# A change to a kernel

A Trainium2 kernel in raw Bass. Each change is traced through the code before it is run; then its result is given, and at the end why.

## The inputs

From the reference program:

~~~python
D_MODEL = 1024
BATCH = 1
SEQ = 1024
DEPTH = 1
DEC_BATCH = 8
DEC_SEQ = 8
PAST_LEN = 8192
PAGE_SIZE = 128
HEAD_DIM = 64
N_RET_HEADS = 8
N_ATT_HEADS = 8
RET_WIDTH = N_RET_HEADS * HEAD_DIM
ATT_WIDTH = N_ATT_HEADS * HEAD_DIM
MIX_WIDTH = RET_WIDTH + ATT_WIDTH
W_IN_COLS = 4 * RET_WIDTH + 3 * ATT_WIDTH
RET_CHUNK = 128
DIL_PATTERNS = ((128, 1), (512, 4), (2048, 16))
MAX_WINDOW = 2048
ATT_BLOCK = 128
N_BUCKETS = 32
MAX_DISTANCE = 2048
ROPE_BASE = 10000.0
D_FF = -(-8 * D_MODEL // (3 * 256)) * 256
NORM_EPS = 1e-6
GN_EPS = 1e-5
kernel_name = 'hymba_retention_dilated_swa_decoder_step'
_drawn_inputs = setup_inputs
def setup_inputs(seed: int = 0) -> dict:
    key = jax.random.key(seed)
    ks = jax.random.split(key, 20)
    f32 = jnp.float32
    L = min(MAX_WINDOW, PAST_LEN)
    nrm = lambda k, shape, s: jax.random.normal(k, shape, f32) * s
    gain = lambda k, shape: 1.0 + 0.05 * jax.random.normal(k, shape, f32)
    return {
        'x_prompt': nrm(ks[0], (BATCH, SEQ, D_MODEL), 1.0),
        'x_sample': nrm(ks[1], (DEC_BATCH, DEC_SEQ, D_MODEL), 1.0),
        'state_ret': nrm(ks[2], (DEPTH, DEC_BATCH, N_RET_HEADS, HEAD_DIM, HEAD_DIM), 1.0),
        'cache_k_win': nrm(ks[3], (DEPTH, DEC_BATCH, L, N_ATT_HEADS, HEAD_DIM), 1.0),
        'cache_v_win': nrm(ks[4], (DEPTH, DEC_BATCH, L, N_ATT_HEADS, HEAD_DIM), 1.0),
        'rel_bias': nrm(ks[5], (N_BUCKETS, N_ATT_HEADS), 0.5),
        'w_in': nrm(ks[6], (DEPTH, D_MODEL, W_IN_COLS), D_MODEL ** -0.5),
        'g_ret': gain(ks[7], (DEPTH, N_RET_HEADS, HEAD_DIM)),
        'w_out': nrm(ks[8], (DEPTH, MIX_WIDTH, D_MODEL), MIX_WIDTH ** -0.5),
        'g_pre_mix': gain(ks[9], (DEPTH, D_MODEL)),
        'g_post_mix': gain(ks[10], (DEPTH, D_MODEL)),
        'g_pre_ffn': gain(ks[11], (DEPTH, D_MODEL)),
        'g_post_ffn': gain(ks[12], (DEPTH, D_MODEL)),
        'w_gu': nrm(ks[13], (DEPTH, D_MODEL, 2 * D_FF), D_MODEL ** -0.5),
        'w_down': nrm(ks[14], (DEPTH, D_FF, D_MODEL), D_FF ** -0.5),
    }
def setup_inputs(seed=0):
    import zlib
    import numpy as np
    out = dict(_drawn_inputs(seed))
    spreads = {}
    factors = {}
    for name, (base, spread) in spreads.items():
        noise = np.random.default_rng([zlib.crc32(name.encode()), seed]).standard_normal(out[name].shape)
        drawn = base * np.exp(spread * noise) if base else spread * noise
        out[name] = __import__('jax').numpy.asarray(drawn.astype(out[name].dtype))
    for name, factor in factors.items():
        out[name] = (out[name] * factor).astype(out[name].dtype)
    return out
~~~

## The kernel

This version passes the check below. Parts that the changes do not touch are left out, as marked.

~~~python
import numpy as np
from contextlib import ExitStack
import concourse.bass as bass
from concourse import mybir
F32 = mybir.dt.float32
F32R = mybir.dt.float32r
ALU = mybir.AluOpType
ACT = mybir.ActivationFunctionType
AXX = mybir.AxisListType.X
D_MODEL, SEQ, DEC_B, DEC_T, PAST = 1024, 1024, 8, 8, 8192
HD, NH, NPAIR = 64, 8, 4
WID = NH * HD
# ... lines 13 to 15 left out
NS = DEC_B * DEC_T
NTOK = SEQ + NS
KT = D_MODEL // 128
PT = SEQ // 128
TT = PT + 1
# ... lines 21 to 23 left out
WIDE, REST, STILES = 8, 1536, 11
# ... lines 25 to 42 left out
def shape_constants():
# ... lines 44 to 54 left out
    lg = np.log1p(-np.exp2(-5.0 - np.arange(NH))).astype(f64)
# ... lines 56 to 69 left out
    c["c_bmask"] = (n[:, None] // DEC_T == np.arange(DEC_B)[None]).astype(np.float32)
# ... lines 71 to 81 left out
    c["c_whose"] = np.repeat(np.eye(3, dtype=np.float32), N_BUCKETS + 1, 0)
    return {k: np.ascontiguousarray(v) for k, v in c.items()}
def copy_windows(eng, A, kept, row, n):
    flat = lambda name: A[name][0].rearrange("b l h d -> b (l h d)")
    for new, old in (("ks_sample", "cache_k_win"), ("vs_sample", "cache_v_win")):
        eng.dma_start(flat(new)[:, bass.ds(row * WID, n * WID)],
# ... lines 88 to 93 stand in the diff
    return t + 2
def known(t, value):
    return isinstance(t, int) and t == value
TAB_ROWS = 128
ORDER = (2, 0, 1, 3, 4, 5, 6)
ROTATED, GATED, SCALED = (1, 2), 3, 4
RING_Z = 4
class RetentionInputs:
    NAMES = (("gain_q", "c_gain_q"), ("gain_k", "c_gain_k"), ("mask", "c_mask"), ("mask_s", "c_mask_s"),
             ("final", "c_final"), ("last_s", "c_last_s"), ("chunk_s", "c_chunk_s"), ("bmask", "c_bmask"))
    def __init__(self, nc, ctx, A):
        sb = lambda n, s: ctx.enter_context(nc.sbuf_tensor(n, s, F32))
        self.A, self.base = A, nc.sbuf_base
        self.zr = [sb(f"zr{t}", [128, 4, NH, HD]) for t in range(2)]
# ... lines 108 to 121 left out
def in_projection(nc, A, z, h_hi, h_lo, ident, kept, tab_row, tab, ret):
    GROUPS = ZC // WID
    HK = KT // 2
# ... lines 125 to 131 left out
    with ExitStack() as ctx:
        sb = lambda n, s, d=F32: ctx.enter_context(nc.sbuf_tensor(n, s, d))
        ps = lambda n, s: ctx.enter_context(nc.psum_tensor(n, s, F32))
        sem = lambda n: nc.alloc_semaphore("p1_" + n)
        w_raw = sb("w_raw", [128, 2, HK, WID])
        w_hi, w_lo = sb("w_hi", [128, 2, KT, WID], F32R), sb("w_lo", [128, 2, KT, WID], F32R)
# ... lines 138 to 140 left out
        rel, dist = sb("rel_row", [N_BUCKETS + 1, NH]), sb("dist_row", [N_BUCKETS + 1, TABW])
        row = sb("row", [NH, TABW])
        THIRD = TABW // 3
        g_rows, gT = sb("g_rows", [KT, 128]), sb("gT", [128, KT])
# ... lines 145 to 147 left out
        part, turned_part = sb("part", [128, 2, NH, HD]), sb("turned_part", [128, 2, NH, HD])
        t_ps = [ps(f"t_ps{i}", [128, HK, 128]) for i in range(2)]
# ... lines 150 to 169 left out
        with nc.Block() as block:
            @block.sync
            def _(sp):
# ... lines 173 to 187 left out
                sp.dma_start(ident[:, :], A["c_ident"]).then_inc(i_landed, 16)
# ... lines 189 to 225 left out
                sp.wait_ge(tab_stored, 16 * NH)
            @block.gpsimd
            def _(pool):
# ... lines 229 to 263 left out
            def _(act):
# ... lines 265 to 268 left out
                def split_weights(k, q):
# ... lines 270 to 272 left out
                    act.copy(w_hi[:, k % 2, HK * q:HK * q + HK, :], w_raw[:, q]).then_inc(w_hi_ready, 1)
# ... lines 274 to 301 left out
                for t in range(TT):
                    n = tile_rows(t)
                    for q in range(2):
                        act.wait_ge(hg_ready, 2 * t + q + 1)
                        act.copy(h_hi[:, HK * q:HK * q + HK, high_at(t)], hg[:, q, :, 0:n]).then_inc(hi_ready, 1)
# ... lines 307 to 324 left out
            def _(dve):
# ... lines 326 to 338 left out
                def rotate(k, t):
# ... lines 340 to 353 left out
                    for a, b in ((0, 32), (32, 0)):
                        mm = dve.scalar_tensor_tensor(turned_part[o, n % 2, :, a:a + 32], x[:, :, b:b + 32], rstd,
                                                      ret.rope[o, t, 1, a:a + 32].unsqueeze(1).broadcast_to([rows, NH, 32]),
# ... lines 357 to 360 left out
                dve.tensor_copy(gT[:, :], t_ps[1][:, 0, 0:KT]).then_inc(g_ready, 1)
                dve.wait_ge(g_ready, 1)
                for t in range(TT):
                    n = tile_rows(t)
                    for q in range(2):
# ... lines 366 to 368 left out
                        dve.tensor_tensor(hg[:, q, :, 0:n], t_ps[q][:, :, 0:n],
# ... lines 370 to 382 left out
                for n in range(3):
                    dve.wait_ge(row_done, n + 1)
                    dve.tensor_copy(row[:, n * THIRD:(n + 1) * THIRD], row_ps[0:NH, n, 0:THIRD]).then_inc(row_ready, 1)
# ... lines 386 to 395 left out
            def _(pe):
                def turn(t):
                    n = tile_rows(t)
                    pe.wait_ge(x_landed[t % 2], 16 * (t // 2 + 1))
                    for q in range(2):
                        if t >= 1:
                            pe.wait_ge(hg_ready, 2 * t + q - 1)
                        for k in range(HK):
                            col = (HK * q + k) * 128
                            mm = pe.transpose(t_ps[q][:, k, 0:n], xt[t % 2][own(t), col:col + 128], ident[own(t), own(t)])
                        mm.then_inc(turned, 1)
                def project(c, par, t):
                    if not isinstance(c, int) or c > 0 or t >= 3:
                        pe.wait_ge(z_evac, TT * c + t - 2)
                    terms = ((h_hi, w_hi), (h_hi, w_lo), (h_lo, w_hi))[:3 if t < PT else 2]
                    first, last = (0, 0), (KT - 1, len(terms) - 1)
                    for k in range(KT):
# ... lines 413 to 416 left out
                def first_pass(t, n):
                    x, w = ((h_hi, w_hi), (h_lo, w_hi), (h_hi, w_lo))[n]
                    for k in range(KT):
# ... lines 420 to 423 left out
                        mm = pe.matmul(z_ps[t][:, :], x[:, k, t * 128:t * 128 + 128], w[:, 0, k, :],
                                       start=(k, n) == (0, 0), stop=(k, n) == (KT - 1, 2))
# ... lines 426 to 429 left out
                pe.transpose(t_ps[1][:, 0, 0:KT], g_rows[:, :], ident[0:KT, 0:KT]).then_inc(g_turned, 1)
# ... lines 431 to 443 left out
                for n in range(3):
                    pe.matmul(row_ps[0:NH, n, 0:THIRD], rel[:, :], dist[:, n * THIRD:(n + 1) * THIRD],
                              start=True, stop=True).then_inc(row_done, 1)
                with pe.Fori(0, (GROUPS - 1) // 2) as i:
                    for par in (1, 0):
                        c = 2 * i + 2 - par
# ... lines 450 to 455 stand in the diff
    K, KEYS = N_BUCKETS + 1, STILES * 128
    rows = staticmethod(lambda g: 66 if g == 2 else 99)
    def __init__(self, nc, ctx, A, tab, bias_p, bias_s):
        sb = lambda n, s, d=F32: ctx.enter_context(nc.sbuf_tensor(n, s, d))
        sem = lambda n: nc.alloc_semaphore("p0_" + n)
        self.A, self.tab, self.bias_p, self.bias_s = A, tab, bias_p, bias_s
        self.rel = sb("rel", [3 * self.K, NH])
# ... lines 463 to 465 left out
        self.ps = ctx.enter_context(nc.psum_tensor("table_ps", [128, 512], F32))
# ... lines 467 to 475 left out
    def load_bias(self, eng):
        for h in range(NH):
            eng.dma_start(self.bias_p[:, h, :], bass.AP(tensor=self.tab.tensor, offset=h * TAB_ROWS * TABW + 127,
                                                        ap=[[TABW - 1, 128], [1, SEQ]])).then_inc(self.bias_landed, 16)
    def finish(self, sp):
        sp.wait_ge(self.bias_landed, 16 * NH)
# ... lines 482 to 494 left out
    def build_samples(self, eng, copy, n, bank):
        eng.wait_ge(self.bias_done, n + 1)
        w = min(512, self.KEYS - 512 * n)
        copy(self.bias_s[:, 512 * n:512 * n + w], bank[:, 0:w]).then_inc(self.bias_ready, 1)
    def sample_products(self, pe, n, bank):
# ... lines 500 to 503 left out
        for g in range(3):
            k = self.rows(g)
            mm = pe.matmul(bank[:, 0:w], self.rel_t[0:k, g].rearrange("n p c r t -> n (p c r t)"),
                           self.dist_s[0:k, g, 512 * n:512 * n + w], start=(g == 0), stop=(g == 2))
        mm.then_inc(self.bias_done, 1)
def retention(nc, A, z, mix, ident, ret, state_p, tab, bias_p, bias_s, kept_on, stored, sout_ready, ahead):
    with ExitStack() as ctx:
        sb = lambda n, s, d=F32: ctx.enter_context(nc.sbuf_tensor(n, s, d))
        ps = lambda n, s: ctx.enter_context(nc.psum_tensor(n, s, F32))
        sem = lambda n: nc.alloc_semaphore("p2_" + n)
        ret.zr += [sb(f"zr{t}", [128, 4, NH, HD]) for t in range(2, TT)]
# ... lines 515 to 519 left out
        S = sb("S", [128, 2, NPAIR, 128])
        kd = sb("kd", [NS, NH, HD])
        oc, sq = sb("oc", [128, 2, NH, HD]), sb("sq", [128, NH, HD])
        stat, mhalf = sb("stat2", [128, TT, 5, NH]), sb("mhalf2", [128, NH])
        mixr, S_out, S_last = kept_on
        S_in = sb("S_in", [128, DEC_B, NPAIR, 128])
        qdm = sb("qdm", [128, NPAIR, DEC_B * NS])
        vm = nc.alloc_sbuf_tensor_at("vm", [NS, DEC_B, WID], F32, offset=ret.base)
        qk_ps = [ps(f"qk_ps{i}", [128, NPAIR, 128]) for i in range(2)]
        in_ps = [ps(f"in_ps{i}", [128, NPAIR, 128]) for i in range(2)]
        o_ps = [ps(f"o_ps{i}", [128, NH, HD]) for i in range(2)]
        su_ps = ps("su_ps", [128, NPAIR, 128])
        (state_landed, qk_turned, qkT_ready, inner_done, inT_ready, update_done, S_ready, last_ready, o_done, sum_ready,
         mean_ready, oc_ready, sq_ready, square_sum_ready, var_ready, rstd_ready, on_ready, mix_ready, cleared, qd_ready,
         kd_ready, vm_ready) = map(
            sem, ("state_landed", "qk_turned", "qkT_ready", "inner_done", "inT_ready", "update_done", "S_ready", "last_ready",
                  "o_done", "sum_ready", "mean_ready", "oc_ready", "sq_ready", "square_sum_ready", "var_ready", "rstd_ready",
                  "on_ready", "mix_ready", "cleared", "qd_ready", "kd_ready", "vm_ready"))
        *mix_stored, state_stored = stored
        sample_ps = (su_ps, *in_ps, o_ps[1])
        SAMPLE = PT
        tables = DistanceTables(nc, ctx, A, tab, bias_p, bias_s)
        table_ps = (tables.ps, *(bank.rearrange("c p n -> c (p n)") for bank in qk_ps))
        def head(t, a, h, n=1):
            return zr[t][0:tile_rows(t), a, h:h + n, :].rearrange("t h d -> t (h d)")
# ... lines 545 to 551 left out
        with nc.Block() as block:
            @block.sync
            def _(sp):
# ... lines 555 to 578 left out
            def _(pool):
# ... lines 580 to 601 left out
            def _(act):
# ... lines 603 to 609 left out
                def square(t):
                    rows = tile_rows(t)
                    act.wait_ge(oc_ready, t + 1)
# ... lines 613 to 625 left out
            def _(dve):
# ... lines 627 to 636 left out
                def sample_queries():
# ... lines 638 to 641 left out
                    dve.tensor_copy(own, qT[:, SAMPLE % 2, :, 0:NS].rearrange("p a (b t) -> p a b t", b=DEC_B)).then_inc(qd_ready, 1)
# ... lines 643 to 658 left out
                def centre(t):
                    rows = tile_rows(t)
                    dve.wait_ge(o_done, t + 1)
                    dve.tensor_reduce(stat[0:rows, t, 0, :], o_ps[t % 2][0:rows], AXX, ALU.add).then_inc(sum_ready, 1)
# ... lines 663 to 667 left out
                    dve.tensor_tensor(oc[0:rows, t % 2], o_ps[t % 2][0:rows], spread(stat[0:rows, t, 1, :], [rows, NH, HD]),
                                      ALU.add).then_inc(oc_ready, 1)
# ... lines 670 to 702 left out
                one_sequence(dve, slice(0, DEC_B // 2 + 1))
# ... lines 704 to 720 left out
            def _(pe):
                def turn(t):
# ... lines 723 to 726 left out
                    for g in range(2):
                        for p in range(NPAIR):
                            mm = pe.transpose(qk_ps[g][:, p, 0:rows], head(t, g, 2 * p, 2), ident[0:rows, 0:rows])
# ... lines 730 to 741 left out
                def update(t):
                    if t:
                        pe.wait_ge(S_ready, t)
                    for p in range(NPAIR):
                        mm = pe.matmul(su_ps[:, p, :], head(t, 1, 2 * p, 2), head(t, 2, 2 * p, 2), start=True, stop=True)
                    mm.then_inc(update_done, 1)
                def output(t):
                    pe.wait_ge(inT_ready, t + 1)
                    if t >= 2:
                        pe.wait_ge(oc_ready, t - 1)
                    for p in range(NPAIR):
                        if t:
                            pe.matmul(o_ps[t % 2][:, 2 * p:2 * p + 2, :].rearrange("t h d -> t (h d)"), qT[:, t % 2, p, :], S[:, t % 2, p, :],
                                      start=True, stop=False)
                        for r in range(2):
                            mm = pe.matmul(o_ps[t % 2][:, 2 * p + r, :], inT[:, r, p, :], head(t, 2, 2 * p + r),
# ... lines 758 to 774 left out
                pe.wait_ge(oc_ready, SAMPLE - 1)
                for p in range(NPAIR):
                    for b in range(DEC_B):
                        pe.matmul(o_ps[0][0:NS, 2 * p:2 * p + 2, :].rearrange("t h d -> t (h d)"),
                                  qdm[:, p, b * NS:b * NS + NS], S_in[:, b, p, :], start=(b == 0), stop=False)
                    for r in range(2):
                        mm = pe.matmul(o_ps[0][0:NS, 2 * p + r, :], inT[0:NS, r, p, 0:NS], head(SAMPLE, 2, 2 * p + r),
# ... lines 782 to 785 left out
                pe.wait_ge(last_ready, 2)
                pe.wait_ge(oc_ready, PT)
                for p in range(NPAIR):
                    for r in range(2):
                        mm = pe.matmul(by_sequence(p, r), kd[:, 2 * p + r, :], vm[:, :, HD * (2 * p + r):HD * (2 * p + r + 1)],
                                       start=True, stop=True)
                    mm.then_inc(update_done, 1)
# ... lines 793 to 798 stand in the diff
        eng.dma_start(dst[:, :, :], rows[:, :, bass.ds((4 + n) * WID + p * 128, 128)]).then_inc(qk_landed, 16)
class Region:
    def __init__(self, nc, lo, hi):
        self.nc, self.next, self.hi = nc, lo, hi
    def __call__(self, name, shape, dtype=F32):
        here = self.next
        self.next += 4 * int(np.prod(shape[1:]))
        assert self.next <= self.hi, name
        return self.nc.alloc_sbuf_tensor_at(name, shape, dtype, offset=here)
def prompt_attention(nc, A, z, mix_t, bias, ident, q_n, k_n, qk_landed, clear, ahead, second_keys, spare, retained, state_s, S_out, sout_ready):
    UNITS, LAST = NPAIR * PT, NPAIR * PT - 1
    RING, PER_PAIR = 3, 28
# ... lines 811 to 818 left out
    on_act = lambda n: n % RING == RING - 1
    act_count = lambda n: (n + 1) // RING
    dve_count = lambda n: n + 1 - (n + 1) // RING
    with ExitStack() as ctx:
        sb = lambda n, s, d=F32: ctx.enter_context(nc.sbuf_tensor(n, s, d))
        ps = lambda n, s: ctx.enter_context(nc.psum_tensor(n, s, F32))
        sem = lambda n: nc.alloc_semaphore("p3_" + n)
        S, O_T = spare("S3", [128, 2, 2, SEQ]), sb("O_T", [128, 2, SEQ])
        diag, rep = spare("diag", [128, 2, 2, 128]), spare("rep", [128, 256])
        v_n = sb("v_n", [128, 2, PT, 128])
        qT, kT = sb("qT", [128, SEQ]), sb("kT", [128, SEQ])
        P_T = sb("P_T", [128, 2, 2, PT, 256])
        least, total, share = (sb(n, [128, UNITS, 2]) for n in ("least", "total", "share"))
        ones = spare("ones", [128, HD])
        S_ps = [ps(f"S_ps{r}", [128, SEQ]) for r in range(2)]
        T_ps = [ps(f"T_ps{i}", [128, 4, 128]) for i in range(RING)]
        O_ps = ps("O_ps", [128, 2, 256])
        v_landed = [sem(f"v_landed{i}") for i in range(2)]
        (act_evac, dve_evac, ones_set, S_done, E_ready, P_ready, T_done, share_ready, diag_ready, rep_ready,
         V_done, O_ready, O_stored) = map(
            sem, ("act_evac", "dve_evac", "ones_set", "S_done", "E_ready", "P_ready", "T_done", "share_ready",
                  "diag_ready", "rep_ready", "V_done", "O_ready", "O_stored"))
        with nc.Block() as block:
            @block.sync
            def _(sp):
                rows = z[0:SEQ, :].rearrange("(t p) c -> p t c", p=128)
                def load_values(p):
                    if p >= 2:
                        sp.wait_ge(V_done, 4 * (p - 1))
                    sp.dma_start(v_n[:, p % 2], rows[:, :, 6 * WID + p * 128:6 * WID + p * 128 + 128]).then_inc(v_landed[p % 2], 16)
# ... lines 849 to 869 left out
            def _(pool):
                pool.memset(ones[:, :], 1.0).then_inc(ones_set, 1)
                clear(pool)
                for g in range(UNITS):
# ... lines 874 to 876 left out
                    for r in range(2):
                        pool.tensor_scalar(diag[:, g % 2, r], ident[:, :], share[:, g, r:r + 1], None,
                                           ALU.mult).then_inc(diag_ready, 1)
            @block.scalar
            def _(act):
                def exp(g, r):
                    n = (tile(g) + 1) * 128
                    act.wait_ge(E_ready, 2 * g + r + 1)
                    act.activation(S[:, g % 2, r, 0:n], S[:, g % 2, r, 0:n], ACT.Exp, bias=least[:, g, r:r + 1], scale=-1.0,
                                   accum_out=total[:, g, r:r + 1]).then_inc(P_ready, 1)
                def evacuate(g):
                    for r in range(2):
                        for i in range(parts(g)):
                            if on_act(turn_at(g, r, i)):
# ... lines 891 to 894 left out
                                act.copy(P_T[:, g // 2 % 2, r, 4 * i:4 * i + top, 128 * (g % 2):128 * (g % 2) + 128],
                                         T_ps[n % RING][:, 0:top, :]).then_inc(act_evac, 1)
# ... lines 897 to 925 left out
            def _(dve):
                def scores(g, r):
# ... lines 928 to 931 left out
                    dve.tensor_tensor_reduce(S[:, g % 2, r, 0:n], S_ps[r][:, 0:n], bias[:, h, SEQ - n:SEQ], -1.0, 3e38,
                                             ALU.add, ALU.min, accum_out=least[:, g, r:r + 1]).then_inc(E_ready, 1)
                def evacuate(g):
                    for r in range(2):
                        for i in range(parts(g)):
                            if not on_act(turn_at(g, r, i)):
# ... lines 938 to 941 left out
                                dve.tensor_copy(P_T[:, g // 2 % 2, r, 4 * i:4 * i + top, 128 * (g % 2):128 * (g % 2) + 128],
                                                T_ps[n % RING][:, 0:top, :]).then_inc(dve_evac, 1)
                def prepare(p):
                    for i in range(4):
                        if not on_act(prep_at(p, i)):
# ... lines 947 to 950 left out
                            src = T_ps[n % RING][:].rearrange("c t n -> c (t n)")
# ... lines 952 to 977 left out
            def _(pe):
                def free(n):
                    if n >= RING and on_act(n - RING):
                        pe.wait_ge(act_evac, act_count(n - RING))
                    elif n >= RING:
                        pe.wait_ge(dve_evac, dve_count(n - RING))
                def prepare(p):
                    pe.wait_ge(qk_landed, 32 * p + 32)
                    for i in range(4):
                        n = prep_at(p, i)
                        free(n)
                        for t in range(4):
                            mm = pe.transpose(T_ps[n % RING][:, t, :], (q_n, k_n)[i // 2][:, 4 * (i % 2) + t, :], ident[:, :])
                        mm.then_inc(T_done, 1)
                def scores(g):
# ... lines 993 to 996 left out
                    if g:
                        pe.wait_ge(E_ready, 2 * g)
                    for k in range(0, n, 512):
                        m = min(n, k + 512)
                        for r in range(2):
                            d = slice(HD * r, HD * r + HD)
                            mm = pe.matmul(S_ps[r][:, k:m], qT[d, q0:q0 + 128], kT[d, k:m], start=True, stop=True)
                    mm.then_inc(S_done, 1)
                def turn(g):
                    for r in range(2):
                        pe.wait_ge(P_ready, 2 * g + r + 1)
                        for i in range(parts(g)):
                            n = turn_at(g, r, i)
                            free(n)
                            for k in range(4 * i, min(tile(g) + 1, 4 * i + 4)):
                                mm = pe.transpose(T_ps[n % RING][:, k % 4, :], S[:, g % 2, r, k * 128:k * 128 + 128], ident[:, :])
                            mm.then_inc(T_done, 1)
                def values(b):
# ... lines 1015 to 1026 left out
                    for k in range(last + 1):
                        c = 128 if k == last else 0
                        for r in range(2):
                            mm = pe.matmul(O_ps[HD * r:HD * r + HD, 0, c:256], v_n[:, p % 2, k, HD * r:HD * r + HD],
# ... lines 1031 to 1034 left out
                scores(0)
                for g in range(UNITS):
                    if g < LAST:
                        scores(g + 1)
                    if g >= 2 and g % 2 == 0:
                        values(g // 2 - 1)
                    turn(g)
# ... lines 1042 to 1047 stand in the diff
    eng.dma_start(K[:, par, WIDE:WIDE + 2, :].rearrange("p j c -> p (j c)"), rest(rows)).then_inc(landed[par], 16)
    eng.dma_start(K[0:DEC_T, par, STILES - 1, :], z[SEQ + b * DEC_T:SEQ + b * DEC_T + DEC_T, 5 * WID:6 * WID]).then_inc(landed[par], 16)
def load_values(eng, A, z, V, landed, b):
    rows, dst = window(A["cache_v_win"], b), V[b % 2]
    eng.dma_start(dst[:, 0:WIDE, :].rearrange("p j c -> p (j c)"), wide(rows, 0, WIDE)).then_inc(landed[b % 2], 16)
    eng.dma_start(dst[:, WIDE:WIDE + 2, :].rearrange("p j c -> p (j c)"), rest(rows)).then_inc(landed[b % 2], 16)
    eng.dma_start(dst[0:DEC_T, STILES - 1, :], z[SEQ + b * DEC_T:SEQ + b * DEC_T + DEC_T, 6 * WID:7 * WID]).then_inc(landed[b % 2], 16)
# ... lines 1055 to 1060 left out
def sample_attention(nc, A, z, mix_t, bias_s, ident, K, V_first, q_n, K_landed, V_landed, q_landed, out, w_b):
    RING, GROUPS, EARLY_KEYS = 4, 3, 7
    KEYS = STILES * 128
# ... lines 1064 to 1070 left out
    def prob_at(b, g):
        return PER * (b + 1) - GROUPS + (EARLY_KEYS if b + 1 < DEC_B else 0) + g
# ... lines 1073 to 1075 left out
    with ExitStack() as ctx:
        sb = lambda n, s, d=F32: ctx.enter_context(nc.sbuf_tensor(n, s, d))
        ps = lambda n, s: ctx.enter_context(nc.psum_tensor(n, s, F32))
        sem = lambda n: nc.alloc_semaphore("p4_" + n)
        V = (V_first, sb("V_second", [128, STILES, WID]))
        KT = sb("KT", [128, 2, NPAIR, KEYS])
        Q = sb("Q", [128, NPAIR, DEC_B, 32])
        E, P_T = sb("E4", [128, KEYS]), sb("P_T4", [128, STILES, 128])
        least, total, share = (sb(n, [128, DEC_B]) for n in ("least4", "total4", "share4"))
        O, O_T = sb("O4", [128, 128]), sb("O_T4", [128, NPAIR, NS])
        T_ps = [ps(f"T4_ps{i}", [128, 4, 128]) for i in range(RING)]
        S_ps = ps("S4_ps", [128, GROUPS * 512])
        O_ps = ps("O_ps4", [128, 4, 128])
        (set_up, q_turned, Q_ready, T_done, act_evac, dve_evac, S_done, E_ready, P_ready, share_ready, V_done, O_ready,
         out_turned, out_ready, stored) = map(
            sem, ("set_up", "q_turned", "Q_ready", "T_done", "act_evac", "dve_evac", "S_done", "E_ready", "P_ready",
                  "share_ready", "V_done", "O_ready", "out_turned", "out_ready", "stored"))
        with nc.Block() as block:
            @block.sync
            def _(sp):
# ... lines 1096 to 1098 left out
                for b in range(2, DEC_B):
# ... lines 1100 to 1104 left out
                sp.wait_ge(T_done, key_at(DEC_B - 2, STILES - 1) + 1)
# ... lines 1106 to 1108 left out
                sp.wait_ge(out_ready, DEC_B)
# ... lines 1110 to 1112 left out
            def _(pool):
# ... lines 1114 to 1116 left out
            def evacuate(eng, copy, evac, b, n, dst):
                eng.wait_ge(T_done, n + 1)
                copy(dst, T_ps[n % RING][:, 0:dst.shape[1], :]).then_inc(evac, 1)
            def keys_out(eng, copy, evac, b, j):
                evacuate(eng, copy, evac, b, key_at(b, j), KT[:, b % 2, :, 128 * j:128 * j + 128])
            def probs_out(eng, copy, evac, b, g):
                eng.wait_ge(V_done, b) if b else None
                evacuate(eng, copy, evac, b, prob_at(b, g), P_T[:, 4 * g:4 * g + len(tiles(g)), :])
            @block.scalar
            def _(act):
                def exp(b):
                    act.wait_ge(E_ready, b + 1)
                    act.activation(E[:, :], E[:, :], ACT.Exp, bias=least[:, b:b + 1], scale=-1.0,
# ... lines 1130 to 1143 left out
                def queries():
                    act.wait_ge(q_turned, 1)
                    act.wait_ge(set_up, 2)
                    for r in range(2):
                        d = slice(HD * r, HD * r + HD)
                        x = act.copy(Q[d, :, :, DEC_T * r:DEC_T * r + DEC_T],
                                     O_ps[d, 2:4, :].rearrange("d x (q b t) -> d (x q) b t", q=2, b=DEC_B))
                    x.then_inc(Q_ready, 1)
                for b in range(DEC_B + 1):
                    for j in range(EARLY_KEYS):
                        if b < DEC_B and on_act(key_at(b, j)):
# ... lines 1155 to 1157 left out
                    for g in range(GROUPS):
                        if b and on_act(prob_at(b - 1, g)):
                            probs_out(act, act.copy, act_evac, b - 1, g)
                    for j in range(EARLY_KEYS, STILES):
                        if b < DEC_B and on_act(key_at(b, j)):
# ... lines 1163 to 1165 left out
                    else:
                        scale(b - 1)
                        if b + 1 < DEC_B:
# ... lines 1169 to 1171 left out
            def _(dve):
                def add_bias(b):
                    dve.wait_ge(S_done, b + 1)
                    if b:
                        dve.wait_ge(T_done, prob_at(b - 1, GROUPS - 1) + 1)
                    dve.tensor_tensor_reduce(E[:, :], S_ps[:, 0:KEYS], bias_s[:, :], -1.0, 3e38, ALU.add, ALU.min,
                                             accum_out=least[:, b:b + 1]).then_inc(E_ready, 1)
# ... lines 1179 to 1181 left out
                for b in range(DEC_B + 1):
                    for j in range(EARLY_KEYS):
                        if b < DEC_B and not on_act(key_at(b, j)):
# ... lines 1185 to 1187 left out
                    for g in range(GROUPS):
                        if b and not on_act(prob_at(b - 1, g)):
                            probs_out(dve, dve.tensor_copy, dve_evac, b - 1, g)
                    for j in range(EARLY_KEYS, STILES):
                        if b < DEC_B and not on_act(key_at(b, j)):
                            keys_out(dve, dve.tensor_copy, dve_evac, b, j)
                    if b < DEC_B:
                        add_bias(b)
            @block.tensor
            def _(pe):
# ... lines 1198 to 1201 left out
                def free(n):
                    if n >= RING and on_act(n - RING):
                        pe.wait_ge(act_evac, act_count(n - RING))
                    elif n >= RING:
                        pe.wait_ge(dve_evac, dve_count(n - RING))
                def turn_keys(b, js):
                    pe.wait_ge(K_landed[b % 2], 48 * (b // 2) + 48)
                    for j in js:
                        n = key_at(b, j)
                        free(n)
                        for p in range(NPAIR):
                            mm = pe.transpose(T_ps[n % RING][:, p, :], K[:, b % 2, j, 128 * p:128 * p + 128], ident[:, :])
                        mm.then_inc(T_done, 1)
                def turn_probs(b):
                    pe.wait_ge(P_ready, b + 1)
                    for g in range(GROUPS):
                        n = prob_at(b, g)
                        free(n)
                        for m, j in enumerate(tiles(g)):
                            mm = pe.transpose(T_ps[n % RING][:, m, :], E[:, 128 * j:128 * j + 128], ident[:, :])
                        mm.then_inc(T_done, 1)
                def turn_queries():
                    pe.wait_ge(q_landed, 16)
                    for p in range(NPAIR):
                        mm = pe.transpose(O_ps[:, 2 + p // 2, NS * (p % 2):NS * (p % 2) + NS], q_n[:, 128 * p:128 * p + 128],
                                          ident[0:NS, 0:NS])
                    mm.then_inc(q_turned, 1)
                def scores(b):
# ... lines 1230 to 1232 left out
                    else:
                        pe.wait_ge(E_ready, b)
                    for g in range(GROUPS):
                        w = keys(g)
                        for p in range(NPAIR):
                            mm = pe.matmul(S_ps[32 * p:32 * p + 32, w], Q[:, p, b, :], KT[:, b % 2, p, w], start=True, stop=True)
                    mm.then_inc(S_done, 1)
                def values(b):
                    copied(prob_at(b, GROUPS - 1))
# ... lines 1242 to 1251 left out
                def turn_out(b):
                    pe.wait_ge(O_ready, b + 1)
                    pe.transpose(O_ps[:, 1, :], O[:, :], ident[:, :]).then_inc(out_turned, 1)
                for b in range(DEC_B + 1):
                    if b < DEC_B:
# ... lines 1257 to 1259 left out
                    if b < DEC_B:
                        turn_keys(b, range(EARLY_KEYS, STILES))
                    if b:
                        values(b - 1)
                    else:
                        turn_queries()
                    if b < DEC_B:
# ... lines 1267 to 1272 stand in the diff
class Layout:
    W_A = BASE
    M_IN = W_A + 2 * HELD * PIECE
    W_B = M_IN + 4 * PIECE
    M_SPLIT = W_B + 2 * HELD * PIECE
    LATE = M_SPLIT + 4 * PIECE
# ... lines 1279 to 1286 left out
    H = GU_FIRST + 4 * PIECE
class OutInputs:
    def __init__(self, nc, A, mix, mix_t):
        at = lambda n, s, o, d=F32: nc.alloc_sbuf_tensor_at(n, s, d, offset=o)
        self.A, self.mix, self.mix_t = A, mix, mix_t
        self.w_hi = (at("wo_hi_a", [128, HELD, D_MODEL], Layout.W_A, F32R), at("wo_hi_b", [128, HELD, D_MODEL], Layout.W_B, F32R))
# ... lines 1293 to 1295 left out
        self.m_n, self.x_n = at("m_n", [128, 2, D_MODEL], Layout.M_IN), at("x_n", [128, 2, D_MODEL], Layout.M_IN + 2 * PIECE)
        self.m_T = self.m_n[:, :, WID:].rearrange("c s (p n) -> c s p n", p=NPAIR)
# ... lines 1298 to 1306 left out
    def load_rows(self, eng, t):
        n = tile_rows(t)
        eng.dma_start(self.m_n[0:n, t % 2, 0:WID], self.mix[t * 128:t * 128 + n, :]).then_inc(self.m_landed[t % 2], 16)
# ... lines 1310 to 1315 left out
    def split(self, pool):
        for k in range(HELD):
            pool.wait_ge(self.w_landed[k], 16)
            pool.tensor_copy(self.w_hi[0][:, k, :], self.w_a[:, k, :]).then_inc(self.split_hi, 1)
            pool.wait_ge(self.split_hi, k + 1)
            pool.tensor_tensor(self.w_lo[0][:, k, :], self.w_a[:, k, :], self.w_hi[0][:, k, :].bitcast(F32),
                               ALU.subtract).then_inc(self.split_lo, 1)
class OutProjection:
    def __init__(self, nc, ctx, A, x_mid, h_hi, h_lo, ident, inputs, w_b):
        at = lambda n, s, o, d=F32: nc.alloc_sbuf_tensor_at(n, s, d, offset=o)
        ps = lambda n, s: ctx.enter_context(nc.psum_tensor(n, s, F32))
        sem = lambda n: nc.alloc_semaphore("p5_" + n)
        self.A, self.x_mid, self.h_hi, self.h_lo, self.ident, self.inputs, self.w_b = A, x_mid, h_hi, h_lo, ident, inputs, w_b
        self.m_hi = at("m_hi", [128, 2, KT, 128], Layout.M_SPLIT, F32R)
        self.m_lo = at("m_lo", [128, 2, KT, 128], Layout.M_SPLIT + 2 * PIECE, F32R)
        late = lambda n, s, i: at(n, s, Layout.LATE + i * PIECE)
        self.y, self.xm, self.xn = late("y5", [128, D_MODEL], 0), late("xm", [128, 2, D_MODEL], 1), late("xn5", [128, D_MODEL], 3)
        self.hg, self.g_post = late("hg5", [128, 2, KT // 2, 128], 4), late("g_post", [128, D_MODEL], 5)
        self.g_rows, self.gT = at("g_rows5", [KT, 128], Layout.SMALL), at("gT5", [128, KT], Layout.SMALL + 512)
# ... lines 1335 to 1337 left out
        self.m_ps, self.x_ps = ps("m5_ps", [128, KT // 2, 128]), [ps(f"x5_ps{i}", [128, KT // 2, 128]) for i in range(2)]
# ... lines 1339 to 1347 left out
    HK = KT // 2
# ... lines 1349 to 1351 left out
    def sync(self, sp, load_gate_up):
# ... lines 1353 to 1359 left out
        for t in range(2, TT):
            sp.wait_ge(self.m_turned, t - 1)
            self.inputs.load_rows(sp, t)
            sp.wait_ge(self.m_lo_ready, t - 1)
            self.inputs.load_turned(sp, t)
# ... lines 1365 to 1375 left out
    def gpsimd(self, pool):
        pool.memset(self.mhalf[:, :], -0.5).then_inc(self.set_up, 1)
        pool.wait_ge(self.set_up, 1)
        for t in range(TT):
# ... lines 1380 to 1382 left out
            pool.wait_ge(self.inputs.x_landed[t % 2], 16 * (t // 2) + 16)
# ... lines 1384 to 1387 left out
            pool.tensor_tensor(self.xm[:, t % 2, :], self.y[:, :], self.inputs.x_n[:, t % 2, :], ALU.add).then_inc(self.xm_ready, 1)
# ... lines 1389 to 1392 left out
    def low(self, pool, t):
        for q in range(2):
# ... lines 1395 to 1397 left out
            pool.tensor_tensor(self.h_lo[cut], self.hg[:, q, :, 0:n], self.h_hi[cut].bitcast(F32), ALU.subtract).then_inc(self.lo_ready, 1)
    def scalar(self, act, split_gate_up):
# ... lines 1400 to 1408 left out
        for k in range(HELD):
            if k == 1:
                mix_high(0)
            act.wait_ge(self.inputs.w_landed[k], 32)
            act.copy(self.inputs.w_hi[1][:, k, :], self.w_b[:, k, :]).then_inc(self.w_hi_ready, 1)
# ... lines 1414 to 1433 left out
    def high(self, act, t):
        for q in range(2):
            act.wait_ge(self.hg_ready, self.half(t, q))
            n = tile_rows(t)
            act.copy(self.h_hi[:, self.HK * q:self.HK * q + self.HK, t * 128:t * 128 + n],
                     self.hg[:, q, :, 0:n]).then_inc(self.hi_ready, 1)
    def vector(self, dve, split_gate_up):
        def mix_low(t):
            dve.wait_ge(self.m_hi_ready, t + 1)
            for q in range(2):
# ... lines 1444 to 1446 left out
                src = self.inputs.m_T[:, t % 2] if q else self.m_ps[:, :, :]
                x = dve.tensor_tensor(dst, src[:, :, 0:n], self.m_hi[cut][:, :, 0:n].bitcast(F32), ALU.subtract)
            x.then_inc(self.m_lo_ready, 1)
        for k in range(HELD):
# ... lines 1451 to 1453 left out
            dve.tensor_tensor(self.inputs.w_lo[1][:, k, :], self.w_b[:, k, :], self.inputs.w_hi[1][:, k, :].bitcast(F32),
                              ALU.subtract).then_inc(self.w_lo_ready, 1)
        dve.wait_ge(self.g_post_landed, 16)
        for t in range(TT):
            if t < PT:
                mix_low(t + 1)
            if t == 0:
                dve.wait_ge(self.g_turned, 1)
                dve.tensor_copy(self.gT[:, :], self.x_ps[0][:, 0, 0:KT]).then_inc(self.g_ready, 1)
# ... lines 1463 to 1482 left out
    def gain(self, dve, t):
        for q in range(2):
# ... lines 1485 to 1487 left out
            dve.tensor_tensor(self.hg[:, q], self.x_ps[q][:, :, :],
                              spread(self.gT[:, self.HK * q:self.HK * q + self.HK], [128, self.HK, 128]),
                              ALU.mult).then_inc(self.hg_ready, 1)
    def tensor(self, pe):
        def turn_mix(t):
            pe.wait_ge(self.inputs.m_landed[t % 2], 32 * (t // 2) + 32)
            if t >= 1:
                pe.wait_ge(self.m_lo_ready, t)
            for k in range(self.HK):
                mm = pe.transpose(self.m_ps[:, k, :], self.inputs.m_n[:, t % 2, 128 * k:128 * k + 128], self.ident[:, :])
            mm.then_inc(self.m_turned, 1)
        def products(t, c, k):
            w_hi, w_lo = (w[k // HELD][:, k % HELD, c:c + 512] for w in (self.inputs.w_hi, self.inputs.w_lo))
            terms = ((self.m_hi, w_hi), (self.m_hi, w_lo), (self.m_lo, w_hi))[:3 if t < PT else 2]
            for n, (x, w) in enumerate(terms):
                mm = pe.matmul(self.y_ps[t % 2][:, c:c + 512], x[:, t % 2, k, :], w, start=(k, n) == (0, 0),
                               stop=(k, n) == (KT - 1, len(terms) - 1))
            return mm
        def project(t):
# ... lines 1507 to 1509 left out
            for c in range(0, D_MODEL, 512):
                for k in range(KT):
                    mm = products(t, c, k)
            mm.then_inc(self.y_done, 1)
        def project_first():
# ... lines 1515 to 1517 left out
                    products(0, c, k)
            for k in range(HELD, KT):
                pe.wait_ge(self.w_lo_ready, k - HELD + 1)
                for c in range(0, D_MODEL, 512):
                    mm = products(0, c, k)
            mm.then_inc(self.y_done, 1)
# ... lines 1524 to 1529 stand in the diff
                pe.transpose(self.x_ps[0][:, 0, 0:KT], self.g_rows[:, :], self.ident[0:KT, 0:KT]).then_inc(self.g_turned, 1)
                continue
            if t < PT:
                turn_mix(t + 1)
            project(t)
            self.turn(pe, t - 1)
    def turn(self, pe, t):
# ... lines 1537 to 1539 left out
        for q in range(2):
            if t >= 1:
                pe.wait_ge(self.hg_ready, self.half(t - 1, q))
            for k in range(self.HK):
                c = (self.HK * q + k) * 128
                mm = pe.transpose(self.x_ps[q][:, k, :], self.xn[:, c:c + 128], self.ident[:, :])
            mm.then_inc(self.x_turned, 1)
def out_and_ffn(nc, A, z, x_mid, h_hi, h_lo, ident, kept, inputs, w_b):
    HK, SUB, GROUP_D = KT // 2, 2, 2 * TT
    GROUPS = D_FF // (128 * SUB)
# ... lines 1550 to 1560 left out
    with ExitStack() as ctx:
        at = lambda n, s, o, d=F32: nc.alloc_sbuf_tensor_at(n, s, d, offset=o)
        ps = lambda n, s: ctx.enter_context(nc.psum_tensor(n, s, F32))
        out = OutProjection(nc, ctx, A, x_mid, h_hi, h_lo, ident, inputs, w_b)
        sem = lambda n: nc.alloc_semaphore("p6_" + n)
        raw, raw_first = at("raw6", [128, 2, D_MODEL], Layout.RAW), at("raw_first", [128, 2, D_MODEL], Layout.GU_FIRST + 2 * PIECE)
        sub = [KT, 2, 128]
# ... lines 1568 to 1579 left out
        d_ps = [t.rearrange("p k n -> p (k n)") for t in (out.m_ps, *out.x_ps, ps("d_ps", [128, 4, 128]))]
# ... lines 1581 to 1598 left out
        with nc.Block() as block:
            @block.sync
            def _(sp):
# ... lines 1602 to 1644 left out
            def _(pool):
# ... lines 1646 to 1672 left out
                for n, (p_out, s_out) in enumerate((("k_prompt", "ks_sample"), ("v_prompt", "vs_sample"))):
                    cols = slice((5 + n) * WID, (6 + n) * WID)
                    pool.dma_start(A[p_out][0, 0].rearrange("s h d -> s (h d)"), z[0:SEQ, cols]).then_inc(kept, 16)
                    pool.dma_start(A[s_out][0, :, L - DEC_T:L].rearrange("b t h d -> b t (h d)"),
                                   z[SEQ:NTOK, cols].rearrange("(b t) c -> b t c", b=DEC_B)).then_inc(kept, 16)
# ... lines 1678 to 1690 left out
            def _(act):
# ... lines 1692 to 1756 left out
            def _(dve):
# ... lines 1758 to 1813 left out
                for u in range(UNITS):
# ... lines 1815 to 1821 left out
                    if u >= 3:
                        t = 3 * u - 9
                        if u == UNITS - 1:
                            dve.wait_ge(f_ready, UNITS * GROUPS)
                            dve.tensor_tensor(fold[:, :], ident[:, 0:NS], ident[:, NS:128], ALU.add).then_inc(fold_ready, 1)
# ... lines 1827 to 1835 left out
            def _(pe):
# ... lines 1837 to 1911 left out
def hymba_layer(nc, A):
# ... lines 1913 to 1918 left out
    with nc.sbuf_tensor("ident", [128, 128], F32) as ident, ExitStack() as for_retention:
# ... lines 1920 to 1922 left out
        with nc.cleanup_on_exit():
            with nc.sbuf_tensor("h_hi", [128, KT, SEQ + 2 * NS], F32R) as h_hi, \
                 nc.sbuf_tensor("h_lo", [128, KT, SEQ], F32R) as h_lo:
# ... lines 1926 to 1959 left out
        with nc.sbuf_tensor("out_inputs", [128, (Layout.W_B - Layout.W_A) // 4], F32):
# ... lines 1961 to 1963 left out
        h_hi, h_lo = (nc.alloc_sbuf_tensor_at(f"h2_{n}", [128, KT, NTOK], F32R, offset=Layout.H + i * KT * 4 * NTOK)
# ... lines 1965 to 1978 left out
~~~

## The check

Each version is built for the chip and then run in the instruction-level simulator with its race detector on. The run must end, and the outputs must be finite and agree with the reference within bounds. A version can fail by a data race, a semaphore race, a deadlock, NaN or inf, wrong values, a read of memory that it has not written, or a refusal by the build. The simulator fills memory that was never written with NaN and refuses most reads of bytes that still belong to an earlier tile.

## Change 1, to the kernel above

~~~diff
--- before.py
+++ after.py
@@ -88,6 +88,9 @@
                       flat(old)[:, bass.ds(row * WID + DEC_T * WID, n * WID)]).then_inc(kept, 16)
 def tile_rows(t):
     return 128 if t < PT else NS
+def keep_awake(pe, bank, x, w, n):
+    for _ in range(n):
+        pe.matmul(bank, x, w, start=True, stop=True)
 def spread(ap, shape):
     return ap.unsqueeze(2).broadcast_to(shape)
 def by(t):
@@ -450,6 +453,7 @@
                         pe.wait_ge(w_lo_ready, 2 * c + 2)
                         for t in range(TT):
                             project(c, par, t)
+                keep_awake(pe, t_ps[0][:, :, :], h_hi[:, 0, 0:128], w_hi[:, 0, 0, :], 16)
 def diagonal(t4, par):
     return t4[HD * par:HD * par + HD, :, HD * par:HD * par + HD]
 class DistanceTables:
@@ -793,6 +797,8 @@
                 pe.wait_ge(qkT_ready, TT)
                 for n in (1, 2):
                     tables.sample_products(pe, n, table_ps[n])
+                pe.wait_ge(oc_ready, TT)
+                keep_awake(pe, o_ps[0][:, :, :], ident[:, :], head(2, 0, 0, NH), 4)
 def load_pair(eng, z, q_n, k_n, qk_landed, p):
     rows = z[0:SEQ, :].rearrange("(t p) c -> p t c", p=128)
     for n, dst in enumerate((q_n, k_n)):
@@ -1042,6 +1048,7 @@
                     if tile(g) == PT - 2 and pair(g) < NPAIR - 1:
                         prepare(pair(g) + 1)
                 values(UNITS // 2 - 1)
+                keep_awake(pe, T_ps[0][:, :, :], ident[:, :], v_n[:, 0, 0:4, :], 4)
 def load_keys(eng, A, z, K, landed, b):
     rows, par = window(A["cache_k_win"], b), b % 2
     eng.dma_start(K[:, par, 0:WIDE, :].rearrange("p j c -> p (j c)"), wide(rows, 0, WIDE)).then_inc(landed[par], 16)
@@ -1267,6 +1274,8 @@
                         scores(b)
                     if b:
                         turn_out(b - 1)
+                pe.wait_ge(E_ready, DEC_B)
+                keep_awake(pe, S_ps[:, 0:512], ident[:, :], E[:, 0:512], 4)
 BASE = 17024
 PIECE = 4 * D_MODEL
 HELD = KT // 2
@@ -1524,6 +1533,7 @@
         turn_mix(0)
         for t in range(TT):
             if t == 0:
+                keep_awake(pe, self.x_ps[0][:, :, :], self.ident[:, :], self.inputs.m_n[:, 0, 0:512], 2)
                 project_first()
                 turn_mix(1)
                 pe.wait_ge(self.g_landed, 16)
~~~

### Trace

1. The hunks in order.
 - `keep_awake(pe, bank, x, w, n)`: n matmuls, each `start=True, stop=True`, no wait and no increment.
 - in_projection tail: 16 matmuls into `t_ps[0]`, reading `h_hi[:, 0, 0:128]` and `w_hi[:, 0, 0, :]`, both F32R.
 - retention tail: wait `oc_ready >= TT` (9), then 4 into `o_ps[0]`, reading `ident` and `head(2, 0, 0, NH)`.
 - prompt_attention tail: 4 into `T_ps[0]`, reading `ident` and `v_n[:, 0, 0:4, :]`.
 - sample_attention tail: wait `E_ready >= DEC_B` (8), then 4 into `S_ps[:, 0:512]`, reading `ident` and `E[:, 0:512]`.
 - OutProjection.tensor: 2 into `x_ps[0]`, after `turn_mix(0)`, reading `ident` and `m_n[:, 0, 0:512]`.

2. In-projection. `t_ps[0]` is [128, 4, 128], 2 KiB, one bank. Its reader is `dve.tensor_tensor(hg[:, q, :, 0:n], t_ps[q]...)`, which raises `hg_ready`. Does PE know the last read (t=8, q=0, value 17) finished? `turn(8)` waits only for 15. Later `project` for t=8 needs h_hi of tile 8, through `hi_ready`, which act raises after `hg_ready` 2t+q+1. The visible order is: hg read, act copy, hi_ready, PE wait on projecting tile 8 (inside left-out lines); then the Fori's `z_evac` waits. Tile 8's projection cannot be right without that. Closed by dependency through hi_ready.

3. Operands there: w_hi parity 0, k 0. GROUPS is 7; the loop runs 3 trips with par 1 then 0, c = 1..6, so slot 0 holds c=6, and PE has already waited for it (`w_lo_ready` 2c+2, low halves being derived from high). No later group overwrites it. `h_hi` columns 0:128: `high_at(t)` covers tile 0, complete. F32R by F32R, moving 512 columns: same kinds as `first_pass`.

4. Retention. Who reads `o_ps[0]` last? Tile 8 (SAMPLE) uses `o_ps[0]`; centre(8) reduces and then makes `oc`, raising oc_ready to 9. Both reads are DVE, before the ninth increment. Does `oc_ready` reach 9? `centre(t)` for all TT; `oc_ready` increments once per tile, and the scalar's `square(t)` waits t+1, so yes. Does DVE's reaching 9 depend on PE work after this point? PE's preceding work is complete: products are issued earlier. No cycle in printed lines. `o_ps[1]` is the sample bank, not `o_ps[0]`.

5. `head(2, 0, 0, NH)` is zr[2], component 0, [128, 512]. Is zr[2] written by anyone late? zr tiles 2.. are `sb` in retention, each its own tile; loaded and, since z rows are already rotated, perhaps only read. PE consumed head(2, ...) already, in turn(2). `ident` fp32 with fp32: legal. Output 512 columns, one bank, and 128 partitions: fits.

6. Prompt attention. `T_ps[0]` is slot 0 of RING 3. Who reads slot 0? Turns n with n % 3 == 0, always evacuated by DVE since on_act is n % 3 == 2. Does PE know the last such n was evacuated? `RING, PER_PAIR = 3, 28`: with 4 pairs, turn totals: per unit 2·parts, parts 1 for tiles 0-3 and 2 for 4-7, so 2·12=24, plus 4 prep: 28 per pair, 112 total, n = 0..111. The last slot-0 n is 111 (111 = 3·37), the very last turn. `values(15)` consumes P_T of g=30,31, which includes turn 111's result, for r=1, k=4..7. So values must wait for its evacuation; lines 1015 to 1026 hold that wait, unseen, yet the k = 7 matmul reads those bytes. Closes by data dependency, with O_ps the separate target.

7. `v_n[:, 0, 0:4, :]`: slot 0, last filled by p=2; reload waited `V_done >= 4(p-1)`, p=2 → 4. No p=4 exists. PE waited v_landed for p=2. Shape [128, 4, 128] against a [128, 4, 128] bank: equal.

8. Sample attention. `S_ps[:, 0:512]` is bank 0 of three. Last reader: `add_bias(7)`, raising `E_ready` to 8. The wait covers it. Operand E: after add_bias, act's `exp(b)` waits `E_ready, b + 1` and rewrites E in place. Is PE's read of E after exp(7)? The added wait alone does not order that, but at b=8 PE runs `turn_probs(7)`, which waits `P_ready >= 8`, raised by exp; then values(7). No add_bias(8), so E is stable.

9. Out projection. Is `x_ps[0]` free at t=0? First writer otherwise is the g_rows transpose, later on PE, start-to-end in queue order; DVE reads only after `g_turned`. `m_n[:, 0, 0:512]` is WID=512 columns, loaded by `load_rows`, m_landed 32 waited in `turn_mix(0)`. The reload of row slot 0 comes at t=2 after `self.m_turned >= 1`: `turn_mix(0)` raises `m_turned` before keep_awake.

10. So for t=2: SP waits `m_turned >= t - 1` = 1, satisfied by `turn_mix(0)`'s last transpose, then `load_rows(sp, 2)` writes `m_n[0:128, 0, 0:512]`. The two new matmuls read the same bytes after that increment, with nothing making SP wait for them. Does an earlier SP wait order it? At t=2 `m_lo_ready` is waited after load_rows. Lines 1353 to 1359 are left out and load only initial things in the visible scheme. A semaphore at 1 says nothing about later PE instructions. So DMA write and PE read are unordered.

11. Weighing: hunks 2 to 5 close on E_ready, oc_ready and data dependencies. The remaining one is a write-after-read on `m_n` slot 0, unordered on every schedule, which a race detector reports regardless of timing. The forecast is a data race in the out projection.

Verdict before the run: it fails with a data race (chance of passing: 10 in 100).

### Result

The version failed with a data race.

~~~text
RaceCondition: Single-core race (core 0)
WRITE(m_n_4602) without proper synchronization with prior op READ(m_n_4602) which is PE instruction #3463, but this WRITE is only synchronized with PE instructions through #3461. The current op is SDMA packets on HWDGE queue of SP (qSPDynamicHW) engines 0,1,2,3,4,5,6,7,8,9,10,11,12,13,14,15 (#214 on engine 0).
Prior Instruction I-8117 :  PE Matmult out=[dt.float32@x5_ps0_set:[[512, 128], [1, 512]]] in=[dt.float32@m_n_4602_set:[[2048, 128], [1, 512]], dt.float32@ident_set:[[128, 128], [1, 128]]] start_tensor_calc=True stop_tensor_calc=True tile_size=(128, 128) tile_position=(0, 0) 
Current Instruction I-6217 :  SP DMACopy wait:S[p5_m_turned]>=1 out=[dt.float32@m_n_4602_set:[[2048, 128], [1, 512]]] in=[dt.float32@mix_scratch_set+131072:[[512, 128], [1, 512]]] queue=qSPDynamicHW mode=Copy oob_is_err=True cce_op=AluOpType.bypass single_packet=False ant_dge_precooked=True  update:S[m_landed0]+=16
~~~

## Trying a fix

Step 10 found it. The WRITE is SP's `load_rows` DMA for t=2, waiting `p5_m_turned` >= 1; the READ is PE #3463, a `keep_awake` matmul, beyond the synchronized #3461. Both reads of `m_n` must precede that increment, so they belong before `turn_mix(0)`.

~~~diff
--- before.py
+++ after.py
@@ -1531,8 +1531,9 @@
                     mm = products(0, c, k)
             mm.then_inc(self.y_done, 1)
+        pe.wait_ge(self.inputs.m_landed[0], 32)
+        keep_awake(pe, self.x_ps[0][:, :, :], self.ident[:, :], self.inputs.m_n[:, 0, 0:512], 2)
         turn_mix(0)
         for t in range(TT):
             if t == 0:
-                keep_awake(pe, self.x_ps[0][:, :, :], self.ident[:, :], self.inputs.m_n[:, 0, 0:512], 2)
                 project_first()
                 turn_mix(1)
~~~

The last transpose of `turn_mix(0)` now raises `m_turned` after both extra matmuls in PE's queue, so SP's reload follows their reads. The added wait for 32 repeats the one `turn_mix(0)` makes, so it adds no deadlock and covers the first read. `x_ps[0]` keeps its later PE writers in queue order, and no count changes. The remaining risk is a fault hidden by this one, though the four earlier phases likely ran before the message. Chance of passing: 90 in 100.

The patched version passed the check.

The run confirms that the new order passes, in the simulator only, since the patched version was not run on a chip. It cures the fault: both reads of `m_n` now precede the increment that frees slot 0. Given up is the place between `turn_mix(0)` and `project_first()`; that turn, and SP's reload behind it, now follow the two matmuls. The other four hunks that call `keep_awake` ran unchanged with it; none was tested alone.

## Why change 1 failed

A semaphore increment on a compute instruction covers that instruction and its engine's compute instructions before it in the queue. Before the change, PE's last read of `m_n` slot 0 for tile 0 was in `turn_mix(0)`, whose `mm.then_inc(self.m_turned, 1)` therefore protected the slot. The added reads stood behind that increment and raised nothing.

On a chip the DMA could overwrite `m_n` during the read, yet the product goes to `x_ps[0]`, which the later transposes overwrite with start semantics; the code uses no result of it. Tile 2's own rows are not altered by a read. So likely only the checker objects.

The trace in hindsight. The forecast was right, and step 10 decided it. Step 2's "`turn(8)` waits only for 15" is right for q = 0: 2·8+0−1 = 15. Step 6's last ring index, 111 = 3·37, checks. Steps 2 and 6 lean on left-out waits in projection and values, and step 8 on a left-out call of `turn_probs`. The failing run stopped in a later phase, and the patched version keeps the same calls there and passes, which settles those doubts for the simulator only. Step 5's "perhaps only read" is a guess about `zr`.

To carry over. When a read is added behind an instruction whose semaphore frees a buffer slot, check which wait lets the next writer overwrite that slot; the increment does not cover the later read.
